# A change to a kernel

A Trainium2 kernel in Tile. Each change is traced through the code before it is run; then its result is given, and at the end why.

## The inputs

From the reference program:

~~~python
D_MODEL = 1024
BATCH = 1
SEQ = 512
DEPTH = 1
CHUNK = 64
EPS = 1e-6
RWKV_HEAD = 64
RWKV_HEADS = 8
RWKV_WIDTH = RWKV_HEADS * RWKV_HEAD
DECAY_LORA = 64
ICLR_LORA = 64
GATE_LORA = 128
GN_EPS = 64e-5
MLSTM_HEADS = 4
MLSTM_DK = 64
MLSTM_DV = 128
MLSTM_QK = MLSTM_HEADS * MLSTM_DK
MLSTM_WIDTH = MLSTM_HEADS * MLSTM_DV
CONV_WIDTH = 4
GATE_SOFTCAP = 15.0
MIX_WIDTH = RWKV_WIDTH + MLSTM_WIDTH
RWKV_COLS = 3 * RWKV_WIDTH + DECAY_LORA + ICLR_LORA + GATE_LORA
MLSTM_COLS = 2 * MLSTM_QK + 2 * MLSTM_WIDTH + 2 * MLSTM_HEADS
IN_COLS = RWKV_COLS + MLSTM_COLS
N_GROUPS = 4
EXPERTS_PER_GROUP = 8
N_EXPERTS = N_GROUPS * EXPERTS_PER_GROUP
TOP_K = 2
D_EXPERT = 256
D_CONV = D_MODEL
CONV_WIDTH_2 = 31
SSM_EXPAND = 2
D_INNER = SSM_EXPAND * D_MODEL
HEAD_DIM = 64
N_SSM_HEADS = D_INNER // HEAD_DIM
D_STATE = 128
SSM_CONV_WIDTH = 4
D_XBC = D_INNER + 2 * N_GROUPS * D_STATE
D_FF = ((8 * D_MODEL // 3 + 255) // 256) * 256
NORM_EPS = 1e-6
LN_EPS = 1e-5
def setup_inputs(seed=0):
    out = dict(first_inputs(seed))
    for name, value in second_inputs(seed + 1).items():
        if name != "x":
            out[name + "_2"] = value
    return out
def setup_inputs(seed=0):
    import zlib
    import numpy as np
    out = dict(_drawn_inputs(seed))
    spreads = {}
    factors = {'ada_b': 4.462,
     'mix_norm_w': 7.935,
     'rwkv_w_up': 22.04,
     'rwkv_k_k': 200.0,
     'rwkv_k_a': 4.494,
     'rwkv_gn_w': 64.0,
     'rwkv_gn_b': 200.0,
     'mlstm_conv_b': 200.0,
     'mlstm_i_b': 64.0,
     'mlstm_hn_w': 64.0,
     'ffn_norm_w': 31.816,
     'moe_b_group': 64.0,
     'moe_b_router': 64.0,
     'b_ada_mix_2': 5.571,
     'conv_dw_b_2': 8.0,
     'conv_ln_w_2': 3.976,
     'conv_ln_b_2': 35.732,
     'ssm_conv_b_2': 8.0,
     'd_skip_2': 8.0,
     'ssm_norm_w_2': 3.068,
     'b_ada_ffn_2': 4.781,
     'rwkv_w0': 8.0,
     'mlstm_conv_w': 8.0,
     'mlstm_f_b': 8.0}
    for name, (base, spread) in spreads.items():
        noise = np.random.default_rng([zlib.crc32(name.encode()), seed]).standard_normal(out[name].shape)
        drawn = base * np.exp(spread * noise) if base else spread * noise
        out[name] = __import__('jax').numpy.asarray(drawn.astype(out[name].dtype))
    for name, factor in factors.items():
        out[name] = (out[name] * factor).astype(out[name].dtype)
    return out
~~~

## The kernel

This version passes the check below. Parts that the changes do not touch are left out, as marked.

~~~python
import math
from contextlib import ExitStack, contextmanager, nullcontext
import concourse.bass as bass
import concourse.tile as tile
from concourse import mybir
from concourse._compat import with_exitstack
F32 = mybir.dt.float32
F32R = mybir.dt.float32r
I32 = mybir.dt.int32
AF = mybir.ActivationFunctionType
ALU = mybir.AluOpType
AX = mybir.AxisListType
# ... lines 13 to 17 left out
class Kern:
# ... lines 19 to 44 left out
    def later(self, gen, q=0):
        self.bg.setdefault(q, []).append(gen)
    def pump(self, n=1, q=0):
        self.credit[q] = self.credit.get(q, 0) + n
        gens = self.bg.get(q, [])
        while self.credit[q] >= 1:
            if not gens:
                self.credit[q] = 0
                break
            try:
                with self.tc.high_priority(offset=-self.LATER[q]):
                    next(gens[0])
                self.credit[q] -= 1
            except StopIteration:
                gens.pop(0)
    def drain(self, q=0):
        while self.bg.get(q):
            self.pump(1, q)
# ... lines 63 to 66 left out
    def v4(self, shape, dt=F32, name="v"):
        return self.pb.tile(list(shape), dt, name=name, tag="v4", bufs=self.nb["v4"])
    def half(self, shape, dt=F32, name="half"):
        return self.pr.tile(list(shape), dt, name=name, tag="h8", bufs=1)
# ... lines 71 to 82 left out
    def pt(self, shape=(128, 512), name="pt"):
        return self.ps.tile(list(shape), F32, name=name, tag="pt", bufs=5)
# ... lines 85 to 136 left out
    def wload(self, w, n0, width, k0=0, nk=NK, deep=False, raw=None):
        m = nk * width
# ... lines 139 to 143 left out
        src = w[k0 * 128:(k0 + nk) * 128, n0:n0 + width].rearrange("(k p) n -> p k n", p=128)
        self.loaded = self.nc.sync.dma_start(raw[:, :m].rearrange("p (k n) -> p k n", n=width), src).ins
        return raw, get, m, width
    def wcut(self, block, after=None, first=None):
        raw, get, m, width = block
# ... lines 149 to 152 left out
        with self.after(first):
            self.nc.scalar.activation(hi[:, :m], raw[:, :m], AF.Copy)
        with self.after(after):
            self.nc.vector.tensor_tensor(lo[:, :m], raw[:, :m], hi[:, :m].bitcast(F32), op=ALU.subtract)
        return tuple(t[:, :m].rearrange("p (k n) -> p k n", n=width) for t in (hi, lo))
    def wblock(self, *args, **kw):
        return self.wcut(self.wload(*args, **kw))
    def ready(self, blocks, *after):
        for w, n0, width in blocks:
            b = self.wload(w, n0, width)
            self.pre.append(self.wcut(b, *after) if len(self.pre) < 2 else b)
    def wnext(self, w, n0, width):
        if not self.pre:
            return self.wblock(w, n0, width)
# ... lines 167 to 173 left out
    def split(self, hi, lo, src):
        self.nc.scalar.activation(hi, src, AF.Copy)
# ... lines 176 to 185 left out
    def proj_half(self, out, w, x, i):
        c = slice(i * 256, i * 256 + 256)
        for k in range(NK):
            for n, (a, b) in enumerate(((0, 0), (0, 1), (1, 0))):
# ... lines 190 to 195 left out
    def ada_acc(self, cs, w, n0, width=1024):
        nc = self.nc
        V = nc.vector
        acc = self.v4([128, 1024], name="acc") if width == 1024 else self.u(name="acc")
        nq = 1024 // width
        for q0 in range(0, 8, nq):
            raw = self.v4([128, nq, width], name="araw")
            nc.sync.dma_start(raw, w[q0 * 128:(q0 + nq) * 128, n0:n0 + width].rearrange("(q p) n -> p q n", p=128))
# ... lines 204 to 226 left out
    def ada_row(self, cs, w, n0, b, name, scale_by=None):
# ... lines 228 to 231 left out
        for h in range(2):
            s = slice(h * 512, (h + 1) * 512)
# ... lines 234 to 246 left out
    def row(self, name):
        r = self.v4([128, 1024], name="row")
# ... lines 249 to 260 left out
    def feature(self, xs, k, scale=None):
# ... lines 262 to 266 left out
        self.nc.scalar.activation(h, p, AF.Copy, scale=scale)
        return h
    def modulate(self, xT, R, scale, shift, keep=False):
# ... lines 270 to 272 left out
    def modulate_part(self, hi, lo, ks, xT, R, scale, shift, keep=False):
# ... lines 274 to 288 left out
        V, A = self.nc.vector, self.nc.scalar
# ... lines 290 to 293 left out
        A.activation(e, e, AF.Exp, scale=-1.0)
        V.tensor_scalar(w, e, 2.0, None, op0=ALU.add)
        V.reciprocal(w, w)
        V.tensor_tensor(w, w, e, op=ALU.mult)
        V.tensor_tensor(w2, w, w, op=ALU.mult)
        cs = [2.0 / (2 * k + 1) for k in range(9)]
        V.tensor_scalar(p, w2, cs[8], cs[7], op0=ALU.mult, op1=ALU.add)
# ... lines 301 to 303 left out
        V.tensor_tensor(p, p, w, op=ALU.mult)
# ... lines 305 to 312 left out
class Residual:
    def __init__(self, K, xsrc, w, y, gate, nk=NK, dst=None, mul=None, weigh=None):
        self.K, self.xsrc, self.w, self.y, self.gate = K, xsrc, w, y, gate
# ... lines 316 to 324 left out
        K = self.K
# ... lines 326 to 329 left out
    def part(self, j, n, halves):
        K, Te = self.K, self.K.nc.tensor
# ... lines 332 to 334 left out
        for i in halves:
            if first:
                self.acc[j, i] = K.mm([128, 2, 256], name="pres")
            for t in range(2):
                o, s = self.acc[j, i][:, t], slice(t * 128, t * 128 + 128)
# ... lines 340 to 346 left out
        K, nc = self.K, self.K.nc
# ... lines 348 to 356 left out
    def rstd(self, i):
        nc, ss, s = self.K.nc, self.ss, slice(2 * i, 2 * i + 2)
        nc.vector.tensor_reduce(ss[:, 4, s], ss[:, 0:4, s].rearrange("p j t -> p t j"), axis=AX.X, op=ALU.add)
# ... lines 360 to 362 left out
class RWKV:
    HEADS = (slice(0, 64), slice(64, 128))
# ... lines 365 to 371 left out
    def __init__(self, K, h, w_in):
        self.K, self.h, self.w = K, h, w_in
# ... lines 374 to 379 left out
        for q in self.HEADS:
# ... lines 381 to 383 left out
        for q in self.HEADS:
# ... lines 385 to 387 left out
        for q in self.HEADS:
# ... lines 389 to 403 left out
        for h, q in enumerate(self.HEADS):
# ... lines 405 to 410 left out
        for j, n in enumerate(("rwkv_w_up", "rwkv_a_up")):
            g.memset(self.lora[j], 0.0)
            nc.sync.dma_start(self.lora[j][j * 64:j * 64 + 64], K.a[n][0])
    def shifted(self, i, name, out=None):
        K, nc = self.K, self.K.nc
# ... lines 416 to 421 left out
        nc.scalar.activation(u, p3, AF.Copy, scale=self.om[:, i:i + 1])
        nc.vector.scalar_tensor_tensor(u[:, :, 1:], p3[:, :, 0:63], mu, u[:, :, 1:], op0=ALU.mult, op1=ALU.add)
        nc.vector.scalar_tensor_tensor(u[:, 1:, 0], p3[:, 0:7, 63], mu, u[:, 1:, 0], op0=ALU.mult, op1=ALU.add)
        K.pump(self.PACE)
        return u
    def project(self):
        K, nc = self.K, self.K.nc
        V, A, Te = nc.vector, nc.scalar, nc.tensor
        flat = lambda x: x.rearrange("p c t -> p (c t)")
        t = flat(self.shifted(12, "wdad"))
        A.activation(t[0:64], t[0:64], AF.Tanh)
        sg, al = [], []
        for p in range(4):
            for j, (lst, b) in enumerate(((sg, "w0"), (al, "a0"))):
# ... lines 436 to 438 left out
                A.activation(o, ps, AF.Tanh, scale=0.5, bias=self.hb[b][:, p:p + 1])
# ... lines 440 to 443 left out
        A.activation(gd, flat(self.shifted(13, "ugd")), AF.Tanh, scale=0.5)
        A.activation(gd, gd, AF.Identity, bias=K.ones[:, 0:1])
# ... lines 446 to 494 left out
    def pair(self, out, lhsT, rhs, start=True, stop=True):
        for s in self.HEADS:
            self.K.nc.tensor.matmul(out[s], lhsT[s], rhs[s], start=start, stop=stop)
    def solve(self):
        K, nc = self.K, self.K.nc
        V, A_, g = nc.vector, nc.scalar, nc.gpsimd
        self.AT = AT = K.half([128, 32, 64], name="AT")
        for p in range(4):
            for hf in range(2):
                ps = K.pt([128, 4, 64], name="pA")
                m = p * 8 + hf * 4
                for i in range(4):
                    q5 = self.q5[p][:, hf * 4 + i]
                    self.pair(ps[:, i], q5[:, 2], q5[:, 1])
                A_.activation(AT[:, m:m + 4], ps, AF.Copy)
            yield
        A = K.v4([128, 32, 32], name="Amat")
        T = self.T = K.v4([128, 32, 32], name="Tmat")
        tmp = K.v4([128, 32, 32], name="Ttmp")
        qs = self.qs = [(slice(q * 32, q * 32 + 32), slice((q % 2) * 32, (q % 2) * 32 + 32)) for q in range(4)]
        for q, f in qs:
            V.transpose(A[q], AT[q, :, f].rearrange("p m t -> p t m"))
        yield
        g.memset(T, 0.0)
        g.memset(T.rearrange("p a b -> p (a b)")[:, 0:1024:33], 1.0)
        for s in range(31):
            n = 31 - s
            V.tensor_tensor(tmp[:, :n, :s + 1], A[:, s + 1:, s:s + 1].to_broadcast([128, n, s + 1]),
                            T[:, s:s + 1, :s + 1].to_broadcast([128, n, s + 1]), op=ALU.mult)
            V.tensor_tensor(T[:, s + 1:, :s + 1], T[:, s + 1:, :s + 1], tmp[:, :n, :s + 1], op=ALU.subtract)
            yield
    def halves(self):
        K, nc = self.K, self.K.nc
        V = nc.vector
        AT, T, qs = self.AT, self.T, self.qs
        Dm = K.v4([128, 32, 32], name="Dm")
        nc.gpsimd.memset(Dm, 0.0)
# ... lines 532 to 537 stand in the diff
            ps = K.pt([128, 16, 32], name="pX")
            for c in range(16):
                self.pair(ps[:, c], AT[:, i * 16 + c], Dm[:, i * 16 + c])
            V.tensor_tensor(X[:, i * 16:i * 16 + 16], ps, low, op=ALU.mult)
            yield
    def join(self):
# ... lines 544 to 554 stand in the diff
            for c in range(8):
                for s in self.HEADS:
                    nc.tensor.matmul(p[s.start:s.start + 32, c], self.X[s, i * 8 + c],
                                     TT[s, i * 8 + c, s.start + 32:s.stop], start=True, stop=True)
            for s in self.HEADS:
                h = slice(s.start, s.start + 32)
                nc.scalar.activation(TT[h, m, s.start + 32:s.stop], p[h], AF.Copy, scale=-1.0)
            yield
    def scan(self):
        K, nc = self.K, self.K.nc
        V, A, Te, g = nc.vector, nc.scalar, nc.tensor, nc.gpsimd
        tile = lambda n, w=128, b=4: K.pr.tile([128, w], F32, name=n, tag="rw_" + n, bufs=b)
        NX = 4
        x4s, bts = [], []
        for i in range(NX):
            if i % 2 == 0:
                x42 = K.v4([128, 2, 4, 128], name="x4")
            x4 = x42[:, i % 2]
            bt = K.pr.tile([128, 128], F32, name="rw_bt%d" % i)
            for q in self.HEADS:
                o = slice(64 - q.start, 128 - q.start)
                g.memset(x4[q, :, o], 0.0)
                g.memset(bt[q, o], 0.0)
            x4s.append(x4)
            bts.append(bt)
        Y = K.half([128, 4, 512], name="yr")
        self.Y = [Y[:, p] for p in range(4)]
        St = [None] * 4
        units = {}
        def prep(n):
            c, p = divmod(n, 4)
            x4, BT = x4s[n % NX], bts[n % NX]
            q5 = self.q5[p][:, c]
            V.tensor_copy(x4[0:64, :, 0:64], q5[0:64, 1:5])
            V.tensor_copy(x4[64:128, :, 64:128], q5[64:128, 1:5])
            al, b, kx, vx = (x4[:, i] for i in range(4))
            g1 = K.pt([128, 384], name="pg1")
            for i, x in enumerate((b, kx, vx)):
                Te.transpose(g1[:, i * 128:(i + 1) * 128], x, K.ident)
            s1 = tile("s1", 384, 5)
            A.activation(s1, g1, AF.Copy)
            units[n] = [s1, None, al, BT, None, None, None]
        def prep2(n):
            c, p = divmod(n, 4)
            x4, BT = x4s[n % NX], bts[n % NX]
# ... lines 600 to 608 left out
            for q in self.HEADS:
                V.tensor_tensor(BT[q, q], g2[q, 2], self.strict[q], op=ALU.mult)
            units[n][1] = MT
        def first(n):
# ... lines 613 to 620 left out
            A.activation(R1, o, AF.Copy)
            units[n][4:6] = [q1, R1]
        def second(n):
# ... lines 624 to 626 left out
            Te.matmul(o, self.TT[:, p * 8 + c], R1, start=True, stop=True)
            SA = tile("SA")
            A.activation(SA, o, AF.Copy, scale=-1.0)
            units[n][6] = SA
        def third(n):
# ... lines 632 to 643 left out
            if c < 7:
                Sn = tile("St", 128, 6)
                pcc = self.pcs[:, p, c:c + 1]
                if c:
                    StP = tile("StP", 128, 3)
                    A.activation(StP, St[p], AF.Copy, scale=pcc)
# ... lines 650 to 657 left out
        for n in range(34):
# ... lines 659 to 668 left out
            K.pump(self.ADA)
            K.pump(self.MIX, 2)
            if n == self.FROM:
                K.later(self.finish(0), 1)
            elif n > self.FROM:
                K.pump(self.FIN, 1)
        K.drain(1)
        K.drain(2)
    def finish(self, half):
        K, nc = self.K, self.K.nc
        V, A, Te = nc.vector, nc.scalar, nc.tensor
        c = slice(half * 256, half * 256 + 256)
        if half == 0:
# ... lines 682 to 715 left out
        nc.gpsimd.tensor_tensor(rs[:, 1].rearrange("p t h -> p (t h)"), rs[:, 0].rearrange("p t h -> p (t h)"),
                                K.mhalf, op=ALU.pow)
        wide = []
        for t in range(2):
            w = K.u([128, 8, 64], name="rsw")
            A.activation(w, rs[:, 1, t, :, None].to_broadcast([128, 8, 64]), AF.Copy)
            wide.append(w.rearrange("p h j -> p (h j)"))
        for _ in range(self.LAG[half]):
            yield
        for p in range(4):
            y = zs[p]
            pr = K.pt([128, 2, 128], name="prs")
            for t in range(2):
                Te.matmul(pr[:, t], wide[t][:, p * 128:(p + 1) * 128], K.ident, start=True, stop=True)
            V.tensor_tensor(y, y, pr.rearrange("p t c -> p (t c)"), op=ALU.mult)
            A.activation(y, y, AF.Identity, scale=K.cols["gn_w"][:, p:p + 1], bias=K.cols["gn_b"][:, p:p + 1])
            V.tensor_tensor(y, y, bv[p], op=ALU.add)
            pg = K.pt([128, 256], name="pgate")
            Te.matmul(pg, self.gup[:, p * 128:(p + 1) * 128], self.gd[:, c], start=True, stop=True)
            V.scalar_tensor_tensor(y, pg, 0.5, y, op0=ALU.mult, op1=ALU.mult)
            if half == 0:
                self.ya.append(K.u([128, 2, 256], F32R, name="ya"))
            K.split(*self.out[half](p), y)
            yield
class MLSTM:
    PACE = 1.21
    def __init__(self, K, h, w_in):
        self.K, self.h, self.w = K, h, w_in
        nc, pc, g = K.nc, K.pc, K.nc.gpsimd
        self.neg = pc.tile([128, 128], F32, name="ml_neg")
        g.memset(self.neg, 0.0)
        g.affine_select(self.neg, self.neg, pattern=[[1, 128]], base=0, channel_multiplier=-1,
                        compare_op=ALU.is_ge, fill=-30000.0)
        self.hw = pc.tile([128, 4], F32, name="ml_hw")
        nc.vector.tensor_scalar(self.hw, K.cols["hn_w"], 0.5, None, op0=ALU.mult)
        self.gb = pc.tile([128, 8], F32, name="ml_gb")
        for j, n in enumerate(("mlstm_i_b", "mlstm_f_b")):
            nc.sync.dma_start(self.gb[:, j * 4:j * 4 + 4], K.a[n].to_broadcast([128, 4]))
    def proj(self, c0, width=128):
        K = self.K
        wb = K.wblock(self.w, 1792 + c0, width)
        p = K.mm(name="pin")
        K.proj_f(p[0:width], wb, 0, width, self.h)
        K.pump(3, 1)
        K.pump(self.PACE)
        return p
    def project(self):
        K, nc = self.K, self.K.nc
        V, A, Te = nc.vector, nc.scalar, nc.tensor
        pg = self.proj(1536, 8)
        gf = K.u([8, 512], name="gf")
        V.tensor_copy(gf, pg[0:8])
        gt = K.pc.tile([128, 4, 8], F32, name="gt")
        pT = K.pt([128, 4, 8], name="pgt")
        for t in range(4):
            Te.transpose(pT[:, t], gf[:, t * 128:(t + 1) * 128], K.ident[0:8, 0:8])
        V.tensor_tensor(gt, pT, self.gb[:, None, :].to_broadcast([128, 4, 8]), op=ALU.add)
        A.activation(gt, gt, AF.Tanh, scale=1.0 / 15)
        V.tensor_scalar(gt, gt, 15.0, None, op0=ALU.mult)
        K.log1pexp(gt[:, :, 4:8], gt[:, :, 4:8], sign=-1.0)
        self.gates = []
        for j in range(2):
            pj = K.pt([4, 512], name="prow")
            for t in range(4):
                Te.transpose(pj[:, t * 128:(t + 1) * 128], gt[:, t, j * 4:j * 4 + 4], K.ident)
            gj = K.u([4, 512], name="grow")
            V.tensor_copy(gj, pj)
            self.gates.append(gj)
        self.decays()
        self.qk = []
        for i in range(4):
            p = self.proj(i * 128)
            acc = K.u(name="qk")
            w = lambda j: K.cols["cw"][:, j * 4 + i:j * 4 + i + 1]
            A.activation(acc, p, AF.Identity, scale=w(3), bias=K.cols["cb"][:, i:i + 1])
            for j in range(3):
                d = 3 - j
                V.scalar_tensor_tensor(acc[:, d:], p[:, 0:512 - d], w(j), acc[:, d:], op0=ALU.mult, op1=ALU.add)
            A.activation(acc, acc, AF.Silu)
            self.qk.append(acc)
        self.v = [K.u([128, 4, 129], name="mv") for _ in range(4)]
        for v in self.v:
            nc.gpsimd.memset(v[:, :, 128:129], 1.0)
        for j in range(2):
            ps = [K.mm([128, 2, 256], name="pv") for _ in range(2)]
            for kh in range(2):
                hi, lo = K.wblock(self.w, 2304 + j * 256, 256, kh * 4, 4)
                for t in range(4):
                    s = slice(t * 128, (t + 1) * 128)
                    o = ps[t // 2][:, t % 2]
                    for k in range(4):
                        xh, xl = self.h[0][:, kh * 4 + k, s], self.h[1][:, kh * 4 + k, s]
                        Te.matmul(o, xh, hi[:, k], start=(kh == 0 and k == 0 and t % 2 == 0), stop=False,
                                  skip_group_check=True)
                        Te.matmul(o, xl, hi[:, k], start=False, stop=False, skip_group_check=True)
                        Te.matmul(o, xh, lo[:, k], start=False, stop=(kh == 1 and k == 3), skip_group_check=True)
                K.pump(3, 1)
            for t in range(4):
                A.activation(self.v[t][:, 2 * j:2 * j + 2, 0:128],
                             ps[t // 2][:, t % 2].rearrange("p (h d) -> p h d", d=128), AF.Copy)
        self.o = []
    def gate(self):
        K, A, i = self.K, self.K.nc.scalar, len(self.o)
        o = K.u(name="mo")
        A.activation(o, self.proj(1024 + i * 128), AF.Tanh, scale=0.5)
        w = self.hw[:, i:i + 1]
        A.activation(o, o, AF.Identity, scale=w, bias=w)
        self.o.append(K.spill(o))
    def decays(self):
        K, nc = self.K, self.K.nc
        V, Te = nc.vector, nc.tensor
        li, lf = self.gates
        row = lambda n: K.u([4, 512], name=n)
        m, cb, r0, r13, r2 = (row(n) for n in ("m", "cb", "R0", "R13", "R2"))
        rows = [r0, r13[:, 0:384], r2[:, 0:256], r13[:, 384:512]]
        V.tensor_tensor_scan(m, lf, li, 0.0, op0=ALU.add, op1=ALU.max)
        one = K.ones[0:4, 0:1]
        for s in range(4):
            n = 512 - 128 * s
            V.tensor_tensor_scan(rows[s], one.to_broadcast([4, n]), lf[:, s * 128:], 0.0, op0=ALU.mult, op1=ALU.add)
            b = slice(s * 128, s * 128 + 128)
            V.tensor_tensor(cb[:, b], li[:, b], rows[s][:, 0:128], op=ALU.subtract)
            V.tensor_tensor(rows[s], rows[s], m[:, s * 128:], op=ALU.subtract)
        pcb = K.pt([128, 2, 4, 4], name="pcb")
        for t in range(4):
            for j, x in enumerate((cb, m)):
                Te.transpose(pcb[:, j, t], x[:, t * 128:(t + 1) * 128], K.ident[0:4, 0:4])
        cols = K.pc.tile([128, 3, 4, 4], F32, name="ml_cols")
        self.colb, self.em = cols[:, 0], cols[:, 2]
        V.tensor_copy(cols[:, 0:2], pcb)
        nc.scalar.activation(self.em, cols[:, 1], AF.Exp, scale=-2.0)
        self.rows = []
        for n, x, w in (("r0", r0, 512), ("r13", r13, 512), ("r2", r2, 256)):
            d = K.pd.tile([4, w], F32, name="ml_" + n)
            nc.gpsimd.dma_start(d, x[:, 0:w])
            self.rows.append(d)
    def weights(self, h):
        K, R = self.K, []
        for d in self.rows:
            w = d.shape[1]
            e = K.u([128, w], name="ex")
            K.nc.sync.dma_start(e, d[h:h + 1, :].to_broadcast([128, w]))
            R.append(e)
        return [R[0], R[1][:, 0:384], R[2], R[1][:, 384:512]]
    def mix(self, Y):
        K, nc = self.K, self.K.nc
        V, A, Te = nc.vector, nc.scalar, nc.tensor
# ... lines 863 to 873 left out
        for h in range(4):
# ... lines 875 to 893 left out
            for i in range(2):
# ... lines 895 to 899 left out
                A.activation(num[:, 2 * i:2 * i + 2], pn, AF.Copy)
# ... lines 901 to 910 left out
            for t in range(4):
                A.activation(sq[:, t], num[:, t, 0:128], AF.Copy, scale=r[:, h, t:t + 1])
# ... lines 913 to 916 left out
def first_norm(K, xs, cs, ada_w, b_scale, b_shift, w_in):
    nc = K.nc
    V, A, Te = nc.vector, nc.scalar, nc.tensor
    def load(n0, width):
        out, nq = [], 1024 // width
        for q0 in range(0, 8, nq):
            raw = K.pr.tile([128, nq, width], F32, name="araw", tag="araw", bufs=16)
            nc.sync.dma_start(raw, ada_w[q0 * 128:(q0 + nq) * 128, n0:n0 + width].rearrange("(q p) n -> p q n", p=128))
# ... lines 925 to 931 left out
    for t in range(NT):
        r = K.rstd(xs[t])
        for j in range(2):
            A.activation(xs[t][j], xs[t][j], AF.Copy, scale=r)
    scale, shift = (K.keep([128, 8], name=n) for n in ("scale_m", "shift_m"))
    rows, xT, accs = [], [], []
    def scale_sums(i, after=None):
# ... lines 939 to 943 left out
        A.activation(r, p, AF.Copy)
        rows.append(r)
    def scaled(i, after=None):
        s = slice(2 * i, 2 * i + 2)
# ... lines 948 to 955 left out
    def shift_sums(i, qs, after=None):
        for q in qs:
# ... lines 958 to 964 left out
    def shifted(i):
        s = slice(4 * i, 4 * i + 4)
# ... lines 967 to 971 left out
    def parts(i, after=None):
# ... lines 973 to 1000 left out
class MixOut:
    def __init__(self, K, x, w, ym, rw):
        self.K, self.src, self.w, self.ym, self.rw = K, x, w, ym, rw
# ... lines 1004 to 1006 left out
    def early(self):
        K, nc = self.K, self.K.nc
        for j in range(4):
            xs = [K.u([128, 2, 256], name="xres") for _ in range(2)]
            for i, x in enumerate(xs):
                nc.sync.dma_start(x, self.src[i * 256:i * 256 + 256, j * 256:j * 256 + 256].rearrange("(t p) c -> p t c", p=128))
            hi, lo = K.wblock(self.w, j * 256, 256, 4, 4)
            for f in range(2):
                c = slice(f * 128, f * 128 + 128)
# ... lines 1016 to 1019 left out
                nc.scalar.activation(x, px, AF.Copy)
# ... lines 1021 to 1038 left out
    def part(self, j, i):
        K = self.K
# ... lines 1041 to 1045 left out
        for f in range(2):
            c = slice(f * 128, f * 128 + 128)
            for k in range(4):
                y = self.rw.out[i](k)
                for n, (a, b) in enumerate(((0, 0), (0, 1), (1, 0))):
# ... lines 1051 to 1060 left out
def first_mixer(K):
    nc, a = K.nc, K.a
    V, A, Te = nc.vector, nc.scalar, nc.tensor
    K.sheet([("c", vec(a["c"])), ("c2", vec(a["c_2"])), ("ada_b", vec(a["ada_b"])), ("nw", vec(a["mix_norm_w"]))], K.pg, nc.sync)
    cs, cs2 = K.silu_c("c"), K.silu_c("c2")
    K.cs2 = cs2
# ... lines 1067 to 1070 left out
        xs.append([K.u(name="x") for _ in range(2)])
        for j in range(2):
            nc.sync.dma_start(xs[t][j], a["x"][0, t * 128:(t + 1) * 128, j * 512:(j + 1) * 512])
    w_in = a["w_in"][0]
    with K.right("start") as K.pr:
        h = first_norm(K, xs, cs, ada_w, part(1), part(0), w_in)
    K.sheet([
        ("mu", vec(a["rwkv_mu"])), ("w0", vec(a["rwkv_w0"])), ("a0", vec(a["rwkv_a0"])),
        ("k_k", vec(a["rwkv_k_k"])), ("k_a", vec(a["rwkv_k_a"])),
        ("r_k", a["rwkv_r_k"].rearrange("o (r h) j -> (o r) (h j)", h=2)),
        ("gn_w", vec(a["rwkv_gn_w"])), ("gn_b", vec(a["rwkv_gn_b"])), ("hn_w", vec(a["mlstm_hn_w"])),
        ("cb", vec(a["mlstm_conv_b"])), ("cw", taps(a["mlstm_conv_w"])),
    ], K.pc)
    K.sheet([("fnw", vec(a["ffn_norm_w"])), ("b2", vec(a["b_ada_mix_2"])), ("nw2", vec(a["norm_mix_w_2"])),
             ("fin", vec(a["final_norm_w"][None, :])), ("b3", vec(a["b_ada_ffn_2"])),
             ("nw3", vec(a["norm_ffn_w_2"]))], K.pg)
    row = lambda j: a["ada_b"][0:1, j * 1024:(j + 1) * 1024]
    w2 = a["w_ada_mix_2"][0]
    K.later(K.ada_cols(cs, ada_w, 2048, part(2), "gate_m"))
    K.later(K.ada_cols(cs, ada_w, 4096, part(4), "scale_f", K.cols["fnw"]))
    K.later(K.ada_row(cs, ada_w, 3072, row(3), "shift_f"))
    moe = MoE(K, K.pd.tile([128, 8, 512], F32, name="x1"))
    K.later(moe.router())
    K.later(K.ada_cols(cs, ada_w, 5120, part(5), "gate_f"))
    K.later(K.ada_cols(cs2, w2, 1024, K.cols["b2"][:, 8:16], "scale_m2", K.cols["nw2"]))
    K.later(K.ada_cols(cs2, w2, 0, K.cols["b2"][:, 0:8], "shift_m2"))
    w3 = a["w_ada_ffn_2"][0]
    K.more = [K.ada_row(cs2, w2, 2048, a["b_ada_mix_2"][0:1, 2048:3072], "gate_m2"),
              K.ada_cols(cs2, w3, 1024, K.cols["b3"][:, 8:16], "scale_f2", K.cols["nw3"]),
              K.ada_cols(cs2, w3, 0, K.cols["b3"][:, 0:8], "shift_f2")]
    for _ in range(EXTRA):
        K.later(K.more.pop(0))
    with K.right("rwkv") as K.pr:
        rw = RWKV(K, h, w_in)
        rw.project()
        ml = MLSTM(K, h, w_in)
        K.later(rw.solve(), 1)
        K.later(rw.halves(), 1)
        ml.project()
        for _ in range(4):
            ml.gate()
        K.drain(1)
        Y = []
        K.later(ml.mix(Y), 2)
        for _ in rw.join():
            K.pump(rw.START, 2)
        ym = K.big([128, 2, 4, 512], F32R, name="ym")
        Y.append(ym)
        R = MixOut(K, a["x"][0], a["w_out"][0], ym, rw)
        rw.ya = []
        rw.out = [lambda p: [rw.ya[p][:, n] for n in range(2)]]
        K.later(R.early(), 2)
        K.later(R.ahead(), 2)
        rw.scan()
        K.drain()
        moe.shift = K.row("shift_f")
        yb = K.big([128, 2, 4, 256], F32R, name="yb")
        rw.out.append(lambda p: [yb[:, n, p] for n in range(2)])
        fin = rw.finish(1)
        for _ in range(7):
            next(fin)
    K.pm = K.late.enter_context(K.right("moe_weights"))
    steps = fin
    for i in range(2):
        for j in range(5):
            if j < 4:
                R.part(j, i)
                moe.prefetch()
            for _ in range(STEPS[i][j]):
                next(steps)
            if j:
                moe.feature(j - 1, i, R.piece(j - 1, i))
        if i == 0:
            steps = moe.take(0)
    for _ in steps:
        pass
# ... lines 1147 to 1149 left out
class MoE:
    CAP = 64
    def __init__(self, K, x1):
        self.K, self.x1 = K, x1
        self.ahead, self.tiles, self.pl, self.rest, self.xs = [], {}, {}, {}, {}
    def router(self):
        K, nc, a = self.K, self.K.nc, self.K.a
        V, G, Te = nc.vector, nc.gpsimd, nc.tensor
# ... lines 1158 to 1163 left out
        self.before = K.pc.tile([128, 128], F32, name="before")
        G.affine_select(self.before, K.ones, pattern=[[1, 128]], base=0, channel_multiplier=-1,
                        compare_op=ALU.is_gt, fill=0.0)
# ... lines 1167 to 1184 left out
        V.tensor_tensor(self.lc, p, br, op=ALU.add)
        V.tensor_tensor(wr, wr, K.cols["scale_f"][:, :, None].to_broadcast([128, 8, 36]), op=ALU.mult)
        yield
    def half(self, shape, name, i):
        if name not in self.tiles:
            self.tiles[name] = self.K.r(shape, name=name)
        return self.tiles[name][:, 2 * i:2 * i + 2]
    def first_max(self, vals, n, name, i):
        V = self.K.nc.vector
        sh = [128, 2, n]
        get = lambda m, what: self.half([128, 4, m], what + name, i)
        mx = get(1, "mx")
        V.tensor_reduce(mx[:, :, 0], vals, axis=AX.X, op=ALU.max)
        eq = self.half([128, 4, n], "eq%d" % n, i)
        V.tensor_tensor(eq, vals, mx.to_broadcast(sh), op=ALU.is_equal)
        rev = self.rev[:, None, 32 - n:].to_broadcast(sh)
        V.tensor_tensor(eq, eq, rev, op=ALU.mult)
        t = self.half([128, 4, 1], "t", i)
        V.tensor_reduce(t[:, :, 0], eq, axis=AX.X, op=ALU.max)
        oh = get(n, "o")
        V.tensor_tensor(oh, rev, t.to_broadcast(sh), op=ALU.is_equal)
        return oh, mx
    def feature(self, j, i, x):
        K, nc = self.K, self.K.nc
        A, Te = nc.scalar, nc.tensor
# ... lines 1210 to 1218 left out
        for k in range(2):
            n = 2 * j + k
            A.activation(xm[:, k], x[:, k], AF.Copy, scale=K.cols["scale_f"][:, n:n + 1])
# ... lines 1222 to 1229 left out
        A.activation(y, p.rearrange("p t k c -> p t (k c)"), AF.Copy)
# ... lines 1231 to 1236 left out
    def take(self, i):
        K, nc = self.K, self.K.nc
        V, A, G, Te = nc.vector, nc.scalar, nc.gpsimd, nc.tensor
# ... lines 1240 to 1247 left out
        A.activation(rows, plog, AF.Copy)
        for t in range(2):
            Te.transpose(pl[:, t], rows[:, t * 128:(t + 1) * 128], K.ident[0:36, 0:36])
        lg = self.half([128, 4, 36], "lg", i)
# ... lines 1252 to 1268 left out
        for j in range(4):
            c = slice(j * 256, (j + 1) * 256)
# ... lines 1271 to 1278 left out
    def route(self, i, lg):
        K, nc = self.K, self.K.nc
        V, A, Te = nc.vector, nc.scalar, nc.tensor
# ... lines 1282 to 1284 left out
        t4 = self.half([128, 4, 4, 8], "t4", i)
        V.tensor_tensor(t4, el.rearrange("p t (g j) -> p t g j", j=8), go4, op=ALU.mult)
        sel = self.half([128, 4, 8], "sel", i)
        V.tensor_reduce(sel, t4.rearrange("p t g j -> p t j g"), axis=AX.X, op=ALU.add)
        o1, m1 = self.first_max(sel, 8, "1", i)
        sel2 = self.half([128, 4, 8], "sel2", i)
# ... lines 1291 to 1293 left out
        for n, o in (("O1", o1), ("O2", o2)):
            q = self.half([128, 4, 4, 8], n, i)
            V.tensor_tensor(q, go4, o[:, :, None, :].to_broadcast([128, 2, 4, 8]), op=ALU.mult)
            O.append(q.rearrange("p t g j -> p t (g j)"))
        M = self.half([128, 4, 32], "M", i)
        V.tensor_tensor(M, O[0], O[1], op=ALU.add)
        return M
    def rank(self, i):
        K, nc = self.K, self.K.nc
        V, Te = nc.vector, nc.tensor
# ... lines 1304 to 1314 left out
        for n, (o, m) in enumerate(todo):
# ... lines 1316 to 1321 left out
    def weigh(self):
        K, nc = self.K, self.K.nc
        V, A = nc.vector, nc.scalar
        T = self.tiles
        gl, gm, m1, m2 = T["lg"][:, :, 0:4], T["mxg"], T["mx1"], T["mx2"]
        O = [T[n].rearrange("p t g j -> p t (g j)") for n in ("O1", "O2")]
        rank = self.ranks
        cm = K.r([128, 1], name="cm")
        V.tensor_reduce(cm, rank[:, 4], axis=AX.X, op=ALU.max)
# ... lines 1331 to 1334 left out
        V.tensor_tensor(ex, gl, gm.to_broadcast([128, 4, 4]), op=ALU.subtract)
        A.activation(ex, ex, AF.Exp)
        gw = K.r([128, 4, 1], name="gw")
        V.tensor_reduce(gw[:, :, 0], ex, axis=AX.X, op=ALU.add)
# ... lines 1339 to 1341 left out
        V.tensor_tensor(e, m2, m1, op=ALU.subtract)
        A.activation(e, e, AF.Exp)
        w1 = K.r([128, 4, 1], name="w1")
        V.tensor_scalar(w1, e, 1.0, None, op0=ALU.add)
# ... lines 1346 to 1349 left out
        V.tensor_scalar(fits, rank, float(self.CAP), None, op0=ALU.is_lt)
        slot = K.r([128, 4, 32], name="slot")
        V.tensor_tensor(slot, rank, self.e64[:, None, :].to_broadcast([128, 4, 32]), op=ALU.add)
        V.tensor_tensor(slot, slot, fits, op=ALU.mult)
# ... lines 1354 to 1357 left out
        for j in range(2):
# ... lines 1359 to 1361 left out
            V.tensor_reduce(f[:, 0], q, axis=AX.X, op=ALU.add)
            V.tensor_copy(self.idx[:, j], f[:, 0])
            q2 = T["t4"].rearrange("p t g j -> p t (g j)")
# ... lines 1365 to 1371 left out
            V.tensor_reduce(f[:, 1], q, axis=AX.X, op=ALU.add)
# ... lines 1373 to 1375 left out
        K = self.K
# ... lines 1377 to 1379 left out
    def gather(self, g):
        K, nc = self.K, self.K.nc
        V, A, Te = nc.vector, nc.scalar, nc.tensor
# ... lines 1383 to 1385 left out
        for k2 in range(4):
            for part in range(2):
                p = K.pt([128, 2, 4, 64], name="pxs")
                for i in range(2):
                    k = k2 * 2 + i
                    for t in range(NT):
                        Te.matmul(p[:, i], src(part, t, slice(k * 128, (k + 1) * 128)), oh[:, t],
                                  start=(t == 0), stop=(t == NT - 1))
                A.activation(xs[:, k2 * 2:k2 * 2 + 2, :, part], p, AF.Copy)
# ... lines 1395 to 1406 left out
    def load(self, deep=None):
# ... lines 1408 to 1410 left out
        if deep is None and self.n < len(self.FIRST):
            deep = self.FIRST[self.n] != "S"
            raw = self.K.v4([128, 1024], name="early") if self.FIRST[self.n] == "V" else None
# ... lines 1414 to 1437 left out
    def experts(self):
        K, nc, a = self.K, self.K.nc, self.K.a
        V, A, G, Te = nc.vector, nc.scalar, nc.gpsimd, nc.tensor
# ... lines 1441 to 1450 left out
        for e in range(32):
# ... lines 1452 to 1463 left out
            for j, w in enumerate((wg, wu)):
# ... lines 1465 to 1486 left out
            def tail(e=e, ah=ah, al=al, wds=wds):
                yo = K.v4([64, 1024], name="yo")
                for j in range(2):
# ... lines 1490 to 1494 left out
                    self.last[j] = V.tensor_copy(o, pd) if j else A.activation(o, pd, AF.Copy)
# ... lines 1496 to 1500 left out
    def overflow(self):
        K, nc, a = self.K, self.K.nc, self.K.a
        V, A, Te = nc.vector, nc.scalar, nc.tensor
# ... lines 1504 to 1506 left out
        with K.tc.If(most > self.CAP):
            x = K.pb.tile([128, 8, 512], F32, name="ox", tag="xs", bufs=2)
            nc.sync.dma_start(x, self.x1)
            hT = [K.v4([128, 2, 512], name="ohT") for _ in range(4)]
            for t in range(4):
                for j in range(2):
                    c = slice(j * 512, (j + 1) * 512)
# ... lines 1514 to 1545 left out
    def combine(self, x3):
        K, nc = self.K, self.K.nc
        V, A, G, Te = nc.vector, nc.scalar, nc.gpsimd, nc.tensor
# ... lines 1549 to 1552 left out
        scale, shift = K.pc.tile([128, 8], F32, name="fscale"), K.cols["shift_m2"]
# ... lines 1554 to 1565 left out
        def add(t):
            c = slice(t * 128, (t + 1) * 128)
            y, y2 = ys[2 * t], ys[2 * t + 1]
            A.activation(y, y, AF.Copy, scale=self.cw[:, 0, t:t + 1])
# ... lines 1570 to 1577 left out
            sq = K.v4([128, 8, 128], name="sq")
# ... lines 1579 to 1596 left out
        def norm(i, ks, R, after=None):
            c = slice(i * 256, i * 256 + 256)
# ... lines 1599 to 1606 left out
        def token_major(t):
            for j in range(2):
# ... lines 1609 to 1614 left out
                else:
                    A.activation(o, p, AF.Copy, scale=r1)
# ... lines 1617 to 1641 left out
class Mixer2:
    def __init__(self, K, xsrc, h):
        self.K, self.x, self.h = K, xsrc, h
# ... lines 1645 to 1652 left out
        g.affine_select(self.tri, K.ones, pattern=[[1, 128]], base=0, channel_multiplier=-1,
                        compare_op=ALU.is_ge, fill=0.0)
# ... lines 1655 to 1666 left out
    def proj(self, c0, width=128):
        K = self.K
        wb = K.wnext(self.w, c0, width)
        p = K.mm(name="pin")
        K.proj_f(p[0:width], wb, 0, width, self.h)
        return p
    def conv_in(self):
        K, nc = self.K, self.K.nc
        self.uc = []
        K.later(self.conv31())
        K.later(self.conv_sums())
        wb = [K.wnext(self.w, c0, 128) for c0 in (1024, 0)]
# ... lines 1679 to 1682 left out
        for i in range(8):
            sg = K.u(name="sgb")
            nc.scalar.activation(sg, self.proj(1024 + i * 128) if i else ps[0], AF.Tanh, scale=0.5)
            K.pump(self.PACE[5] if i else 0)
            pa = self.proj(i * 128) if i else ps[1]
# ... lines 1688 to 1691 left out
            K.pump(self.PACE[5])
            K.pump(1, 1)
        K.drain(1)
    def conv31(self):
        K, nc = self.K, self.K.nc
        V, A = nc.vector, nc.scalar
# ... lines 1698 to 1719 left out
        V, G = self.K.nc.vector, self.K.nc.gpsimd
# ... lines 1721 to 1724 left out
        K, nc = self.K, self.K.nc
        V, A, Te = nc.vector, nc.scalar, nc.tensor
# ... lines 1727 to 1741 left out
        V.tensor_tensor(ss, ss, last, op=ALU.add)
# ... lines 1743 to 1748 left out
        K, nc = self.K, self.K.nc
        V, A = nc.vector, nc.scalar
# ... lines 1751 to 1759 left out
    def conv_out(self):
        K, nc = self.K, self.K.nc
        V, A = nc.vector, nc.scalar
        gs = []
        for i in range(8):
            sg = K.u(name="sgc")
            A.activation(sg, self.proj(7200 + i * 128), AF.Tanh, scale=0.5)
            K.pump(self.PACE[6])
            gs.append(sg)
            while i == 4 and len(self.his) < 8:
                K.pump()
        mh, ml = [], []
        for i in range(8):
# ... lines 1773 to 1776 left out
            K.pump(3)
# ... lines 1778 to 1785 left out
    def conv4(self, i):
        K, nc = self.K, self.K.nc
        V, A = nc.vector, nc.scalar
        p = self.proj(4096 + i * 128)
        c = K.u(name="xbc")
        w = lambda j: K.cols["sw"][:, j * 24 + i:j * 24 + i + 1]
        A.activation(c, p, AF.Identity, scale=w(3), bias=K.cols["sb"][:, i:i + 1])
# ... lines 1793 to 1796 left out
    def group_in(self, g):
        K = self.K
        out = []
        for i in (16 + g, 20 + g, 4 * g, 4 * g + 1, 4 * g + 2, 4 * g + 3):
            out.append(self.conv4(i))
            K.pump(self.PACE[0], 1)
            K.pump(self.PACE[1])
        for i in range(4 * g, 4 * g + 4):
            z = K.u(name="z")
            K.nc.scalar.activation(z, self.proj(2048 + i * 128), AF.Copy)
            out.append(z)
            K.pump(self.PACE[0], 1)
            K.pump(self.PACE[1])
# ... lines 1810 to 1813 left out
    def steps(self):
        K, nc = self.K, self.K.nc
        V, A, Te = nc.vector, nc.scalar, nc.tensor
# ... lines 1817 to 1828 left out
        K.log1pexp(self.dt, self.dt, sign=1.0)
# ... lines 1830 to 1850 left out
    def ssd(self, g, tiles):
        K, nc = self.K, self.K.nc
        V, A, Te = nc.vector, nc.scalar, nc.tensor
        B, C, X, Z = tiles[0], tiles[1], tiles[2:6], tiles[6:10]
        ch = lambda x, c: x[:, c * 128:(c + 1) * 128]
        hs = slice(8 * g, 8 * g + 8)
# ... lines 1857 to 1862 left out
        A.activation(bt, pbt, AF.Copy)
# ... lines 1864 to 1869 left out
        def decays(i):
            h0 = 8 * g + 2 * i
            E = K.v4([128, 2, 4, 128], name="E")
# ... lines 1873 to 1875 left out
            for hh in range(2):
                s = slice(hh * 64, hh * 64 + 64)
# ... lines 1878 to 1889 left out
        for c in range(4):
            p = K.pt(name="pxT")
            for i in range(4):
                Te.transpose(p[:, i * 128:(i + 1) * 128], ch(X[i], c), K.ident)
# ... lines 1894 to 1900 left out
        for c in range(3):
# ... lines 1902 to 1906 left out
            if c == 0:
                A.activation(sn, p, AF.Copy)
# ... lines 1909 to 1913 left out
        for i in range(4):
# ... lines 1915 to 1918 left out
            for c in range(4):
                for hh in range(2):
                    s = slice(hh * 64, hh * 64 + 64)
# ... lines 1922 to 1927 left out
            y = X[i]
# ... lines 1929 to 1943 left out
        for i in range(4):
            y = X[i]
# ... lines 1946 to 1950 left out
        K, y = self.K, self.y[len(yh)]
# ... lines 1952 to 1955 left out
    def ssm_out(self):
        K, nc, a = self.K, self.K.nc, self.K.a
        V, A, Te = nc.vector, nc.scalar, nc.tensor
        gs, yh, yl = [], [], []
        for i in range(8):
            sg = K.u(name="sgs")
            A.activation(sg, self.proj(8224 + i * 128), AF.Tanh, scale=0.5)
            gs.append(sg)
            K.pump(self.PACE[2], 1)
            K.pump(self.PACE[3])
# ... lines 1966 to 1971 left out
        for i in range(8):
            p = K.mm(name="pso")
            for kh in range(2):
# ... lines 1975 to 1978 left out
                K.pump(self.PACE[4])
            V.scalar_tensor_tensor(gs[i], gs[i], 1.0, p, op0=ALU.add, op1=ALU.mult)
    PACE = (0.9, 0.7, 1.1, 1.0, 1.0, 1.2, 2.4)
def second_mixer(K, x3, h):
# ... lines 1983 to 1985 left out
    K.later(m.steps(), 1)
    m.conv_in()
    m.y = []
    for g in range(4):
        K.later(m.ssd(g, m.group_in(g)), 1)
    m.his, m.los = [], []
    m.ssm_out()
    K.later(m.conv_norm())
    for g in K.more:
        K.later(g)
# ... lines 1996 to 1998 left out
    K.nc.vector.tensor_scalar(gate, gate, 0.5, None, op0=ALU.mult)
    fin = K.v4([128, 1024], name="fin")
    K.nc.gpsimd.dma_start(fin, a["final_norm_w"][None, :].to_broadcast([128, 1024]))
    c = [slice(i * 256, i * 256 + 256) for i in range(2)]
    R = Residual(K, x3, a["w_out_2"][0], lambda k, i: (mh[k][:, c[i]], ml[k][:, c[i]]), gate, dst=x4, weigh=fin)
    scale, shift = K.cols["scale_f2"], K.cols["shift_f2"]
    h = K.big(dt=F32R, name="hhi"), K.big(dt=F32R, name="hlo")
    def norm(i):
# ... lines 2007 to 2009 left out
        for j in range(4):
            x, p = K.u([128, 2, 256], name="xn"), K.pt([128, 2, 256], name="xtp")
            for t in range(2):
                if t or i:
                    nc.vector.tensor_scalar(x[:, t], R.x[j, i][:, t], r[:, t:t + 1], None, op0=ALU.mult)
                else:
                    nc.scalar.activation(x[:, t], R.x[j, i][:, t], AF.Copy, scale=r[:, t:t + 1])
# ... lines 2017 to 2026 left out
    for i in range(2):
        for j in range(4):
# ... lines 2029 to 2031 left out
            for n in R.blocks:
                R.part(j, n, (i,))
                K.pump(2, 2)
            R.piece(j, i)
        K.later(norm(i), 2)
    K.drain(2)
    return x4, h
def second_ffn(K, x4, h, dst):
    a, nc = K.a, K.nc
    V, A = nc.vector, nc.scalar
    K.later(K.ada_row(K.cs2, a["w_ada_ffn_2"][0], 2048, a["b_ada_ffn_2"][0:1, 2048:3072], "gate_f2"))
    fnw = K.v4([128, 1024], name="fnw2")
# ... lines 2044 to 2052 left out
    for i in range(22):
# ... lines 2054 to 2060 left out
        V.tensor_tensor(s, s, ps[1], op=ALU.mult)
# ... lines 2062 to 2065 left out
        K.pump()
    K.drain()
    gate = K.row("gate_f2")
    c = [slice(i * 256, i * 256 + 256) for i in range(2)]
# ... lines 2070 to 2079 left out
    def end(i):
        rstd = R.rstd(i)
        yield
        for j in range(4):
            x = R.x[j, i]
            for t in range(2):
# ... lines 2086 to 2090 left out
                else:
                    A.activation(x[:, t], x[:, t], AF.Copy, scale=r)
            (nc.sync if j % 2 else nc.scalar).dma_start(R.view(dst, j, i), x)
            yield
    for i in range(2):
        for n in R.blocks:
            R.part(3, n, (i,))
            K.pump(1, 2)
        R.piece(3, i, mul=False)
        K.later(end(i), 2)
    K.drain(2)
@with_exitstack
def kernel_body(ctx: ExitStack, tc: tile.TileContext, a, out):
    K = Kern(ctx, tc, a)
    with ExitStack() as K.late:
        with K.stage("mix1", u2=19, v4=5):
            moe = first_mixer(K)
        with K.stage("moe", u2=5, v4=4):
            x3, h = first_moe(K, moe)
    with K.stage("mix2", u2=50, v4=4):
        x4, h = second_mixer(K, x3, h)
    with K.stage("ffn", u2=58, v4=5):
# ... lines 2113 to 2143 left out
~~~

## The check

Each version is built for the chip and then run in the instruction-level simulator with its race detector on. The run must end, and the outputs must be finite and agree with the reference within bounds. A version can fail by a data race, a semaphore race, a deadlock, NaN or inf, wrong values, a read of memory that it has not written, or a refusal by the build. The simulator fills memory that was never written with NaN and refuses most reads of bytes that still belong to an earlier tile. Tile gives a tile its slot at its first write; tiles of one tag take their slots in the order in which the code first writes them, while other ready work may be reordered; a deadlock over slots is found when the kernel is built. The race detector takes semaphore waits and drains, with what follows from them, as order. Queue order serves between TensorE's matmuls and transposes, except in the row-tile case below; on another engine it does not order a compute instruction's write after an earlier compute instruction's read, whatever the distance. It also counts as data races, when nothing orders them, two engines on one PSUM bank and 32-partition quadrant, reads included; two matmuls from different row tiles of one tiling mode into one bank and quadrant; and two Pool instructions in which different Q7 cores both read or both write the same 16 partitions, the cores being counted from each operand's start partition. A wait on an engine's compute instruction covers its earlier compute instructions. Most reads of SBUF or PSUM bytes last written under another tensor's name are refused, padding included.

## Change 1, to the kernel above

~~~diff
--- before.py
+++ after.py
@@ -532,6 +532,10 @@
         for q, f in qs[0::2]:
             V.transpose(Dm[q].rearrange("p m t -> p t m"), T[q].rearrange("p t s -> p s t"))
         yield
+        self.T2 = K.v4([128, 32, 32], name="T2")
+        for q in range(4):
+            V.transpose(self.T2[qs[q][0]].rearrange("p m t -> p t m"), T[qs[q][0]])
+            yield
         self.X = X = K.v4([128, 32, 32], name="X")
         low = self.mlow[:, None, :].to_broadcast([128, 16, 32])
         for i in range(2):
@@ -544,11 +548,18 @@
         K, nc = self.K, self.K.nc
         V = nc.vector
         self.TT = TT = K.big([128, 32, 128], name="TT")
-        nc.gpsimd.memset(TT, 0.0)
-        yield
-        for n, (q, f) in enumerate(self.qs):
-            V.transpose(TT[q, :, n * 32:n * 32 + 32].rearrange("p m t -> p t m"), self.T[q])
-            yield
+        for n in (1, 3):
+            q = self.qs[n][0]
+            nc.scalar.activation(TT[q, :, n * 32:n * 32 + 32], self.T2[q], AF.Copy)
+        yield
+        for n in (0, 2):
+            q = self.qs[n][0]
+            V.tensor_copy(TT[q, :, n * 32:n * 32 + 32], self.T2[q])
+        for s in self.HEADS:
+            o = slice(64 - s.start, 128 - s.start)
+            nc.gpsimd.memset(TT[s, :, o], 0.0)
+            nc.gpsimd.memset(TT[s.start + 32:s.stop, :, s.start:s.start + 32], 0.0)
+        yield
         for i in range(4):
             m = slice(i * 8, i * 8 + 8)
             p = K.pt([128, 8, 32], name="pTT")
~~~

### Trace

1. The hunks.
- Hunk 1, in `halves`: a new tile `self.T2`, [128, 32, 32] fp32, pool `pb`, tag "v4". Four VectorE transposes `T[q]` into `T2[q]`, with four new yields. It is written before `X`.
- Hunk 2, in `join`: the whole-tile memset of `TT` and the four transposes into `TT` go. Two ScalarE copies (quadrants 1, 3), two VectorE copies (quadrants 0, 2) from `T2`, and four GpSimd memsets on parts of `TT` come in. Yields before the `i` loop go from 5 to 2. No PSUM tile changes.

2. Slot count of tag "v4". `K.stage("mix1", u2=19, v4=5)` and `bufs=self.nb["v4"]` give 5 slots. A tile keeps its slot from first write to last access.
- `A` ("Amat"): written by `V.transpose(A[q], ...)`, last read at s = 30 of `solve`.
- `T`: written by `g.memset(T, 0.0)`; last read was in `join`, now the fourth transpose into `T2`.
- `tmp`: lives through the s loop of `solve`.
- `Dm`: written by `memset(Dm, 0.0)`, last read by `self.pair(ps[:, c], AT[...], Dm[...])` at i = 1, c = 15.
- `T2`: lives from `halves` to the copies in `join`.
- `X`: written at i = 0 of `halves`, last read at i = 3 of `join`.

3. The live sets by point.
- Old, at the first write of `X`: `T`, `Dm`, `X` = 3. `A` and `tmp` are done.
- New, at the first write of `T2`: `T`, `Dm`, `T2` = 3.
- New, at the first write of `X`: `T` can be released, as its last readers need only `T2`'s slot. `Dm`, `T2`, `X` = 3.
- New, at the start of `join`: `T2`, `X` = 2; old: `T`, `X` = 2.
The peak of this chain stays 3, the same as `A`, `T`, `tmp` in `solve`.

4. Can the other "v4" users close a cycle with the new tile? Queue 0 runs `ada_cols`/`ada_row`, and `ada_acc` takes `acc` and `raw` from "v4". With width 1024, `nq` = 1, so `acc` lives over eight `raw` tiles and needs one more slot: 2. 3 + 2 = 5, which fits. Each `raw` is written by `nc.sync.dma_start(raw, ...)`; its readers are in lines 204 to 226, left out. At the `T2` write the worst printed set is `T`, `Dm`, `acc`, `raw`, `T2` = 5. `Dm` is traced after s = 30, so `A` and `tmp` have no reader behind `T2`.

5. Does the pacing shift move `halves` next to other tiles? Queue 1 credits before `K.drain(1)`: `proj` pumps 3 per call, 1 + 4 calls in `project` = 15, the `j, kh` loop 4 × 3 = 12, four `gate()` calls 12; total 39. `solve` yields 4 + 1 + 31 = 36. The last `gate()` thus gives credits 37 to 39 to `halves`: old, the `Dm` step and both `X` steps; new, the `Dm` step and `T2` quadrants 0 and 1. `K.drain(1)` then traces quadrants 2, 3 and both `X` steps. Between them stand only `K.pump(self.PACE)` on queue 0 and the tail of `gate`. Both `T2` and `X` are written in trace before `join` names them.

6. The shorter `join`: `K.pump(rw.START, 2)` runs 6 times instead of 9, so `ml.mix(Y)` is less far on when `Y.append(ym)` runs. Fewer steps before the append cannot reach `Y` earlier than before. The rest is pumped by `K.pump(self.MIX, 2)` and `K.drain(2)` in `scan`. The body of `mix` and the values of `START`, `MIX` are left out. In `scan` the two `x42` tiles each need a "v4" slot, as before; with `T2` and `X` that makes at most 4 of this chain.

7. Are the values in `TT` the same? Old: `V.transpose(TT[q, :, n*32:n*32+32].rearrange("p m t -> p t m"), T[q])`. New: the same input `T[q]`, output `T2[q].rearrange("p m t -> p t m")`, so element (p, m, t) of `T2[q]` gets what (p, m, n·32 + t) of `TT` got. The copies move [32, 32, 32] to [32, 32, 32] on the same partitions: n = 1 partitions 32–63 into columns 32–63, n = 3 partitions 96–127 into 96–127, n = 0 into 0–31, n = 2 partitions 64–95 into 64–95. `qs[q][0]` is `slice(q*32, q*32+32)`, so all 128 partitions of `T2` are written under its name before any read. `T` is final after s = 30.

8. With the full memset gone, is every byte of `TT` written? By quadrant row and 32-column block:
- Partitions 0–31: block 0 copy; block 1 by `activation(TT[h, m, 32:64], p[h], ...)` over i = 0..3, m = 0–7 up to 24–31; blocks 2, 3 by `memset(TT[0:64, :, 64:128])`.
- 32–63: block 0 by `memset(TT[32:64, :, 0:32])`; block 1 copy; blocks 2, 3 the same wide memset.
- 64–95: blocks 0, 1 by `memset(TT[64:128, :, 0:64])`; block 2 copy; block 3 by the activation, columns 96:128.
- 96–127: blocks 0, 1 wide memset; block 2 by `memset(TT[96:128, :, 64:96])`; block 3 copy.
All sixteen blocks have a writer before `Te.matmul(o, self.TT[:, p * 8 + c], R1, ...)`.

9. The matmul in `join` reads `TT[s, i*8+c, s.start+32:s.stop]`: partitions 0–63, columns 32–63. Does it read partitions 0–31 of block 1 before they are written? At i = 0, c = 0 the moving operand is `TT[0:64, 0, 32:64]`. Partitions 32–63 come from the ScalarE copy. Partitions 0–31, columns 32–63, are written only by `activation(TT[h, m, s.start+32:s.stop], p[h], ...)`, which comes after this matmul and consumes its result. Step 8 covered the final read only; this earlier read relied on `nc.gpsimd.memset(TT, 0.0)`.

10. Check each new memset against that block. For s = 0:64: `TT[0:64, :, 64:128]` has the wrong columns; `TT[32:64, :, 0:32]` is the lower-left block, not the upper-right. For s = 64:128 the matmul reads `TT[64:128, m, 96:128]`; partitions 64–95 there are missed by `TT[64:128, :, 0:64]` and `TT[96:128, :, 64:96]`. The copies with n = 0, 2 write columns 0–31 and 64–95. The same holds for i = 2 (m = 16–23) and i = 3 (m = 24–31): each m is read before its activation writes it. So 32 partitions × 32 columns per matmul are unwritten under `TT`'s name.

11. What do those bytes hold? `TT` comes from `K.big`, whose body is left out. `K.big` tiles or other tiles may have held that memory; this late in the stage, after the projections, reused bytes under another name are refused as a read. If the slot were fresh it would hold NaN, and the read would be one of memory that nothing has written.

12. Remaining places. The four Pool memsets: [0:64] columns 64–127 and [32:64] columns 0–31 write partitions 32–63 with cores counted from different starts, 0 and 32. The columns are disjoint, so whether Tile puts a wait between them is not settled by printed lines; a data race report is possible, likewise for [64:128] and [96:128]. These come before the matmul. Operands are fp32 SBUF, with starts 0, 32, 64, 96, and each new instruction has at most one input.

13. Weighing. Certain on every schedule: the first matmul of `join` reads the upper-right blocks of `TT` that nothing has written. Possible and earlier: a Pool core race between neighbouring memsets. A slot deadlock is not shown by the count. The run is expected to stop at the unwritten read, with the Pool race second and NaN third.

Verdict before the run: it reads memory that it has not written, or goes out of bounds (chance of passing: 3 in 100).

### Result

The version read memory that it had not written, or went out of bounds.

~~~text
RuntimeError: Attempt to read data for sbuf tensor TT_2089 (id: 284) accessed memory that's potentially conflicting with
  - hlo_187 (line 77, id: 54)
~~~

## Trying a fix

Steps 9 and 10 found it: `TT_2089` is `TT` in `join`, refused over bytes of `hlo_187`. The dropped whole memset had zeroed the upper-right blocks. Supply both before the matmul, and keep all pieces off Pool because of the core overlap in step 12.

~~~diff
--- before.py
+++ after.py
@@ -558,6 +558,7 @@
         for s in self.HEADS:
             o = slice(64 - s.start, 128 - s.start)
-            nc.gpsimd.memset(TT[s, :, o], 0.0)
-            nc.gpsimd.memset(TT[s.start + 32:s.stop, :, s.start:s.start + 32], 0.0)
+            V.memset(TT[s, :, o], 0.0)
+            V.memset(TT[s.start + 32:s.stop, :, s.start:s.start + 32], 0.0)
+            V.memset(TT[s.start:s.start + 32, :, s.start + 32:s.stop], 0.0)
         yield
         for i in range(4):
~~~

The third memset writes partitions 0–31, columns 32–63 and partitions 64–95, columns 96–127, so all sixteen blocks are written before the first matmul and its operand has the zeros it had before. VectorE has no Q7 cores, which removes the possible Pool race. No tile is added, and the slot count stays. The remaining risk is a fault in the changed pacing of `ml.mix` that the refused read hid; that looks small. Chance of passing: 88 in 100.

The patched version passed the check.

The pass confirms that the upper-right blocks were the gap; the patched version was not run on a chip. The third memset cures the fault. Moving the two other memsets to VectorE was not tested alone, and it may be more than was needed. It gives up the change's use of GpSimd for these memsets beside VectorE's copies.

## Why change 1 failed

The rule comes from the check: most reads of bytes last written under another tensor's name are refused, even when a later instruction writes them. Before the change, `nc.gpsimd.memset(TT, 0.0)` gave every block a writer ahead of the matmul, including the two that `join` fills only from that matmul's result.

On a chip (not run) the stale bytes would meet the same rows of `X`, masked by `low`; `mlow` is not printed. Finite leftovers likely vanish against zeros and non-finite ones would not, so harm is unsettled.

The trace in hindsight. Steps 9 and 10 decided it and hold. Steps 4, 6 and 11 rested on left-out lines (readers of `raw`, `mix`, `K.big`). The message settles step 11: the bytes were reused. The build finished, so there was no slot deadlock. Step 12's Pool race was not reported in the failing run, which stopped at the read; the patched version has none of these memsets on Pool, so its pass does not settle that question.

To carry over. When a whole-tile memset is replaced by partial writes, check coverage at each reader in order, not only at the last: a matmul operand spanning 64 partitions can include a block that is written only afterwards, from that matmul's own result.
